# A change to a kernel

A Trainium2 kernel in raw Bass. Each change is traced through the code before it is run; then its result is given, and at the end why.

## The inputs

From the reference program:

~~~python
D_MODEL = 1024
BATCH = 1
SEQ = 1024
DEPTH = 1
DEC_BATCH = 1
DEC_SEQ = 64
PAST_LEN = 256
CHUNK = 64
HEAD_DIM = 64
QBLOCK = 128
EPS = 1e-6
A_HEADS = 4
B_HEADS = 4
B_KV_HEADS = 2
B_WINDOW = 128
B_PREV_CHUNKS = B_WINDOW // CHUNK
C_HEADS = 4
C_QK_DIM = HEAD_DIM // 2
D_HEADS = 4
D_PREV_CHUNKS = 8
D_BAND = D_PREV_CHUNKS * CHUNK
D_REL_CLIP = 128
T5_BUCKETS = 32
T5_MAX_DIST = 128
T5_HEADS = B_HEADS + C_HEADS
FFN_HIDDEN = -(-8 * D_MODEL // (3 * 256)) * 256
IN_SPLITS = (A_HEADS * HEAD_DIM, A_HEADS * HEAD_DIM, A_HEADS * HEAD_DIM,
             B_HEADS * HEAD_DIM, B_KV_HEADS * HEAD_DIM, B_KV_HEADS * HEAD_DIM,
             C_HEADS * HEAD_DIM, C_HEADS * HEAD_DIM, C_HEADS * HEAD_DIM,
             D_HEADS * HEAD_DIM, D_HEADS * HEAD_DIM, D_HEADS * HEAD_DIM)
IN_WIDTH = sum(IN_SPLITS)
MIX_WIDTH = (A_HEADS + B_HEADS + C_HEADS + D_HEADS) * HEAD_DIM
kernel_name = 'hybrid_stream_encoder_step'
F32 = jnp.float32
_drawn_inputs = setup_inputs
def setup_inputs(seed: int = 0) -> dict:
    key = jax.random.key(seed)
    ks = jax.random.split(key, 20)
    nrm = jax.random.normal
    lb = min(B_WINDOW, PAST_LEN)
    ld = min(D_BAND, PAST_LEN)
    return {
        'x_prompt': nrm(ks[0], (BATCH, SEQ, D_MODEL), F32),
        'x_sample': nrm(ks[1], (DEC_BATCH, DEC_SEQ, D_MODEL), F32),
        'cache_a_kv': nrm(ks[2], (DEPTH, DEC_BATCH, PAST_LEN, 2, A_HEADS, HEAD_DIM), F32),
        'cache_b_kv': nrm(ks[3], (DEPTH, DEC_BATCH, lb, 2, B_KV_HEADS, HEAD_DIM), F32),
        'cache_c_kv': nrm(ks[4], (DEPTH, DEC_BATCH, PAST_LEN, 2, C_HEADS, HEAD_DIM), F32),
        'cache_d_kv': nrm(ks[5], (DEPTH, DEC_BATCH, ld, 2, D_HEADS, HEAD_DIM), F32),
        'norm_attn_g': 1.0 + 0.02 * nrm(ks[6], (DEPTH, D_MODEL), F32),
        'w_in': nrm(ks[7], (DEPTH, D_MODEL, IN_WIDTH), F32) * D_MODEL ** -0.5,
        'w_out': nrm(ks[8], (DEPTH, MIX_WIDTH, D_MODEL), F32) * MIX_WIDTH ** -0.5,
        'b_sinks': 0.5 * nrm(ks[9], (DEPTH, B_HEADS), F32),
        'c_lambda': 0.1 * nrm(ks[10], (DEPTH, 4, C_QK_DIM), F32),
        'c_subln_g': 1.0 + 0.02 * nrm(ks[11], (DEPTH, HEAD_DIM), F32),
        'd_rel_bias': 0.1 * nrm(ks[12], (DEPTH, 2 * D_REL_CLIP + 1, D_HEADS), F32),
        't5_bias': 0.1 * nrm(ks[13], (T5_BUCKETS, T5_HEADS), F32),
        'norm_ffn_g': 1.0 + 0.02 * nrm(ks[14], (DEPTH, D_MODEL), F32),
        'w_gate': nrm(ks[15], (DEPTH, D_MODEL, FFN_HIDDEN), F32) * D_MODEL ** -0.5,
        'w_up': nrm(ks[16], (DEPTH, D_MODEL, FFN_HIDDEN), F32) * D_MODEL ** -0.5,
        'w_down': nrm(ks[17], (DEPTH, FFN_HIDDEN, D_MODEL), F32) * FFN_HIDDEN ** -0.5,
        'final_norm_g': 1.0 + 0.02 * nrm(ks[18], (D_MODEL,), F32),
    }
def setup_inputs(seed=0):
    import zlib
    import numpy as np
    out = dict(_drawn_inputs(seed))
    spreads = {}
    factors = {'norm_attn_g': 2.732,
     'b_sinks': 64.0,
     'c_lambda': 5.618,
     'c_subln_g': 6.926,
     'd_rel_bias': 8.0,
     'norm_ffn_g': 4.244,
     'final_norm_g': 8.433,
     'cache_a_kv': 2.687}
    for name, (base, spread) in spreads.items():
        noise = np.random.default_rng([zlib.crc32(name.encode()), seed]).standard_normal(out[name].shape)
        drawn = base * np.exp(spread * noise) if base else spread * noise
        out[name] = __import__('jax').numpy.asarray(drawn.astype(out[name].dtype))
    for name, factor in factors.items():
        out[name] = (out[name] * factor).astype(out[name].dtype)
    return out
~~~

## The kernel

This version passes the check below. Parts that the changes do not touch are left out, as marked.

~~~python
from contextlib import ExitStack
import numpy as np
import concourse.bass as bass
from concourse import mybir
F32 = mybir.dt.float32
F32R = mybir.dt.float32r
ALU = mybir.AluOpType
ACT = mybir.ActivationFunctionType
AX = mybir.AxisListType.X
P = 128
D_MODEL = 1024
SEQ = 1024
DEC = 64
PAST = 256
ROWS = SEQ + DEC
NT = 9
ND = D_MODEL // P
IN_WIDTH = 2816
NIN = IN_WIDTH // P
FFN = 2816
NF = FFN // P
CHUNKS = [(0, 384), (384, 384), (768, 320)]
EPS = 1e-6
NEG = -1e30
LAM_INIT = 0.2
STRIP = 384
QT = {"A": 0, "B": 6, "C": 10, "D": 16}
KTILE = {"A": 2, "B": 8, "C": 12, "D": 18}
K_TILES = [2, 3, 8, 12, 13, 18, 19]
V_TILES = [4, 5, 9, 14, 15, 20, 21]
KC = {"A": 0, "B": 2, "C": 3, "D": 5}
ROW_OFF = {"A": 0, "B": 256, "C": 384, "D": 640}
KV_W = 896
O_TILES = [0, 1, 6, 7, 10, 11, 16, 17]
REACH = {"A": 99, "B": 1, "C": 99, "D": 4}
SAMPLE = 8
def rows_of(j):
    return P if j < NT - 1 else DEC
# ... lines 39 to 56 left out
    def key_width(self, b):
        return P if b < self.past else self.last_w
def plan_jobs():
    jobs, units = [], []
    for mixer in "ABCD":
        for i in range(NT):
            for head in range(4):
                unit = []
                for part in range(2 if mixer == "C" else 1):
                    jobs.append(Job(len(jobs), mixer, i, head, part))
                    unit.append(jobs[-1])
                units.append(unit)
    return jobs, units
def build(nc, x_prompt, x_sample, cache_a, cache_b, cache_c, cache_d, norm_attn_g, w_in, w_out,
# ... lines 71 to 74 left out
    NJ, NU = len(jobs), len(units)
# ... lines 76 to 79 left out
    def unit_at(r):
        return ends.get(r)
    def block_at(r):
        u = unit_at(r)
        return u if u is not None and units[u][0].head == 3 else None
    T_LAG, PV_LAG, NORM_LAG, OT_LAG = 2, 3, 4, 5
# ... lines 86 to 97 left out
    with ExitStack() as ctx:
        def sem(name):
            return ctx.enter_context(nc.semaphore(name))
        def sb(name, shape, dt=F32, to=None):
            return (to or ctx).enter_context(nc.sbuf_tensor(name, shape, dt))
        acc = ctx.enter_context(nc.psum_tensor("acc", [P, 8 * 512], F32))
        def bank(b, width=512, rows=P, at=0):
            return acc[0:rows, b * 512 + at:b * 512 + at + width]
        ident = sb("ident", [P, P])
# ... lines 107 to 143 left out
        hT = sb("hT", [P, NIN, ROWS], F32, r2)
# ... lines 145 to 167 left out
        bias_early = sb("bias_early", [P, 12, 2 * P], F32, p1)
        p1.close()
        K_SLOTS = 6
# ... lines 171 to 177 left out
        o_rows = sb("o_rows", [P, 2, 256], F32, p3)
        probs_e = sb("probs_e", [P, 2, D_MODEL], F32, p3)
        oT_one = sb("oT_one", [64, 2, P], F32, p3)
        p3.close()
        p4 = ExitStack()
        wo_hi = sb("wo_hi", [P, ND, D_MODEL], F32R, p4)
        p4.close()
        dn_hi = sb("dn_hi", [P, 2, D_MODEL], F32R)
        dn_lo = sb("dn_lo", [P, 2, D_MODEL], F32R)
        ffn_raw = sb("ffn_raw", [P, 6, D_MODEL], F32)
        RAW = [4, 5, 0, 1, 2, 3]
        x_in = [hT[:, 13 + j, 0:D_MODEL] for j in range(NT)]
        xs1 = [hT[:, 9 + s, 0:D_MODEL] for s in range(3)]
        xg1 = [hT[:, (8, 12)[s // 2], 512 * (s % 2):512 * (s % 2) + 512] for s in range(4)]
        select = [hT[:, 1 + c, 0:STRIP] for c in range(4)]
        strips = hT[0:4, 2:5, STRIP:2 * STRIP]
        flip = hT[:, 1, STRIP:STRIP + P]
        table = hT[:, 1, 512:544].rearrange("p (c h) -> p c h", c=4)
        hankel = [hT[:, 5 + g, 0:D_MODEL] for g in range(3)]
        SELECT_ROWS = (32, P, P, 1)
        prob_slot = [hT[:, 9, 0:D_MODEL], probs_x[:], probs_e[:, 0, :], probs_e[:, 1, :]]
        keep_scan = [hT[:, 4, 0:D_MODEL + 1], hT[:, 5, 0:D_MODEL + 1]]
        pt_hi = [hT_r[:, 14 + s, 0:D_MODEL].rearrange("p (b q) -> p b q", q=P) for s in range(2)]
        pt_lo = [hT_r[:, 20 + s, 0:D_MODEL].rearrange("p (b q) -> p b q", q=P) for s in range(2)]
        WO_TILE = [2, 3, 4, 5, 8, 12, 0, 1]
        EARLY_WO = 6
        wo_raw = [hT[:, t, 0:D_MODEL] for t in WO_TILE]
        wo_lo = [hT_r[:, t, 0:D_MODEL] for t in WO_TILE]
        xs2 = hT[:, 10:12, 0:D_MODEL]
        xg2 = hT[:, 9, 0:D_MODEL].rearrange("p (s n) -> p s n", s=2)
        consts_in = sem("consts_in")
        x_loaded = [sem(f"x_loaded{j}") for j in range(NT)]
        ident_ready = sem("ident_ready")
        consts_ready = sem("consts_ready")
        sq_done = sem("sq_done")
        ms_done = sem("ms_done")
        rstd_ready = sem("rstd_ready")
        xs_ready = sem("xs_ready")
        xt_ready = sem("xt_ready")
# ... lines 217 to 222 left out
        proj_ready = sem("proj_ready")
        proj_copied = sem("proj_copied")
# ... lines 225 to 230 left out
        hankel_in = sem("hankel_in")
        flipped = sem("flipped")
# ... lines 233 to 240 left out
        bias_copied = sem("bias_copied")
# ... lines 242 to 304 left out
        def x_dram(j):
            return xp[j] if j < NT - 1 else xsm
# ... lines 307 to 318 left out
        def kv_target(m, j):
            if j == NT - 1:
                t = kv_sample[m]
                return t[t.shape[0] - DEC:t.shape[0]]
            t = kv_prompt[m]
            at = j * P - (SEQ - t.shape[0])
            return t[at:at + P] if at >= 0 else None
        N_KROW = [sum(kv_target(m, j) is not None for m in "ABCD") for j in range(NT)]
        block = ctx.enter_context(nc.Block())
        N_CACHE = 7
        prep = []
        n_eng = {"act": 0, "dve": 0}
        def add_prep(kind, info, engine):
            prep.append((kind, info, engine, n_eng[engine]))
            n_eng[engine] += 1
        def add_rows(kind, tiles):
            for j in range(NT):
                add_prep(kind, (j, 0, tiles[:4]), "act")
                add_prep(kind, (j, 4, tiles[4:]), "dve")
# ... lines 338 to 340 left out
        V_PREP = len(prep)
        add_rows("v", V_TILES)
        def wait_prep(eng, n):
            _, _, engine, index = prep[n]
            eng.wait_ge(prep_act if engine == "act" else prep_dve, index + 1)
        def copy_prep(eng, copy, n, kind, info, done):
            eng.wait_ge(prep_ready, n + 1)
            if kind == "c":
                b, lo, hi = info
                copy(kT_cache[:, lo:hi, b * P:(b + 1) * P],
                     bank(n % 4, P * (hi - lo)).rearrange("p (k n) -> p k n", n=P)).then_inc(done, 1)
                return
            j, at, tiles = info
# ... lines 354 to 356 left out
            dst = k_rows[0:rows, j % K_SLOTS] if kind == "k" else v_rows[0:rows, j]
            copy(dst[:, at * P:at * P + w], bank(n % 4, w, rows)).then_inc(done, 1)
        def qk_parts(m):
            t, k, c = QT[m], KTILE[m], KC[m]
            def cut(at, to):
                cols = slice(at, to)
                parts = [(hT[:, t + i, cols], q_hi[:, i, cols], hT_r[:, t + i, cols]) for i in range(2)]
                if m == "B":
                    return parts + [(hT[:, k, cols], k_hi[:, 0, cols], hT_r[:, k, cols]),
                                    (kT_swap[:, cols], k_hi[:, 1, cols], kT_swap_r[:, cols])]
                return parts + [(hT[:, k + i, cols], k_hi[:, i, cols], hT_r[:, k + i, cols]) for i in range(2)]
# ... lines 368 to 372 left out
        def v_parts(m):
            w, at = width[m], ROW_OFF[m]
            old = slice(1, 2) if m == "B" else slice(0, 2)
            new = [(v_rows[:, x:y, at:at + w], v_hi[:, x:y, 0:w], v_rows_r[:, x:y, at:at + w])
                   for x, y in ((0, EARLY_BLOCKS), (EARLY_BLOCKS, 5), (5, NT - 1))]
            return new + [
                    (v_rows[0:DEC, NT - 1, at:at + w], v_hi[0:DEC, NT - 1, 0:w], v_rows_r[0:DEC, NT - 1, at:at + w]),
                    (v_cache[:, old, at:at + w], v_hi[:, NT + old.start:NT + 2, 0:w], v_cache_r[:, old, at:at + w])]
        OUT_SPLITS = [("o", e, c) for e in range(2) for c in range(3)] + [("o", e, 0) for e in range(2, ND)]
        OUT_SPLITS += [("w", e, None) for e in range(ND)]
        OUT_SPLITS += [("o", e, c) for c in (1, 2) for e in range(2, ND)]
        CHUNK_SPLITS = [12, 18, 24]
        EARLY_BLOCKS = 2
        EARLY_ROWS = EARLY_BLOCKS * P
        QK_PARTS, QK_EARLY = 10, 4
        V_PARTS, V_EARLY = 5, 1
        V_ROUND = 2
# ... lines 390 to 404 left out
        def wait_weights(eng, u):
            mixer = units[u][0].mixer
            if mixer == "A":
                eng.wait_ge(weights_ready, u + 1)
            elif mixer == "C":
                eng.wait_ge(combined, u + 1 - first_unit["C"])
            else:
                eng.wait_ge(exp_done, units[u][-1].n + 1)
# ... lines 413 to 418 left out
        def slot_free(eng, n):
            if n >= 4:
                eng.wait_ge(batch_ready, last_batch_of_unit[unit_of[n - 4]] + 1)
        @block.sync
        def _(sp):
            def load_x(j):
                sp.dma_start(x_in[j][0:rows_of(j)], x_dram(j)).then_inc(x_loaded[j], 16)
            def load_win(s):
                sp.dma_start(win_raw[:, s], win_v[:, :, s * P:(s + 1) * P]).then_inc(win_loaded[s], 16)
            load_x(0)
            sp.dma_start(gain_attn[:], norm_attn_g.rearrange("l (d p) -> p (l d)", p=P),
                         allow_slow_non_contiguous=True).then_inc(consts_in, 16)
            load_x(1)
            load_x(2)
            sp.dma_start(table[0:32, 0], t5_bias).then_inc(select_in, 16)
            rel = d_rel_bias.rearrange("l r h -> (l r) h")
            for c, n in ((0, P), (1, P), (2, 1)):
                sp.dma_start(table[0:n, 1 + c, 0:4], rel[c * P:c * P + n]).then_inc(select_in, 16)
            for c, n in enumerate(SELECT_ROWS):
                sp.dma_start(select[c][0:n], bias_select[c, 0:n]).then_inc(select_in, 16)
            load_win(0)
            for j in range(3, NT):
                load_x(j)
            load_win(1)
            sp.dma_start(gain_ffn[:], norm_ffn_g.rearrange("l (d p) -> p (l d)", p=P),
                         allow_slow_non_contiguous=True).then_inc(consts_in, 16)
            sp.dma_start(sinks[:], bass.AP(b_sinks.tensor, 0, [[0, P], [1, 4]])).then_inc(consts_in, 16)
            sp.dma_start(subln[:], bass.AP(c_subln_g.tensor, 0, [[0, P], [1, 64]])).then_inc(consts_in, 16)
            sp.dma_start(lam_in[:], bass.AP(c_lambda.tensor, 0, [[0, P], [1, 128]])).then_inc(consts_in, 16)
            sp.wait_ge(strip_copied, 3)
            sp.dma_start(strips_dram, strips).then_inc(strips_out, 16)
            sp.wait_ge(strips_out, 16)
            for g in range(3):
                sp.dma_start(hankel[g].rearrange("p (h n) -> p h n", h=4),
                             bass.AP(strips_dram.tensor, g * STRIP, [[1, P], [3 * STRIP, 4], [1, 2 * P]]))\
                    .then_inc(hankel_in, 16)
            def cached(which, kv, done):
                for m in "ABCD":
                    for b in range(2):
                        if m == "B" and b == 0:
                            continue
                        rows = cache_v[m][0:P] if m == "B" else cache_v[m][b * P:(b + 1) * P]
                        at = ROW_OFF[m]
                        sp.dma_start(which[:, b, at:at + width[m]], rows[:, kv]).then_inc(done, 16)
            cached(k_cache, 0, cache_in)
            for m in "BD":
# ... lines 465 to 481 left out
            for m in "ABCD":
# ... lines 483 to 489 left out
                if m == "A":
                    cached(v_cache, 1, vcache_in)
                    for a, b in ((0, 64), (64, 0)):
                        sp.dma_start(kT_swap[a:a + 64, 0:ROWS], hT[b:b + 64, KTILE["B"], :]).then_inc(swap_in, 16)
                        sp.dma_start(kT_swap[a:a + 64, ROWS:ROWS + P], kT_cache[b:b + 64, KC["B"], P:2 * P])\
                            .then_inc(swap_in, 16)
# ... lines 496 to 507 left out
            def load_ffn(i, s):
                if s < 4:
                    src = (wg_v, wu_v)[s % 2][:, :, bass.ds((i * 2 + s // 2) * P, P)]
                    dst = ffn_raw[:, RAW[s]].rearrange("p (d n) -> p d n", n=P)
                else:
                    src = wd_v[bass.ds((i * 2 + (s - 4)) * P, P), :]
                    dst = ffn_raw[:, RAW[s]]
                sp.dma_start(dst, src).then_inc(raw_loaded[s], 16)
            for s in range(2):
                load_ffn(0, s)
# ... lines 518 to 539 left out
        def _(pe):
            def split_product(out, a_hi, a_lo, b_hi, b_lo, first, last):
                pe.matmul(out, a_hi, b_hi, start=first, stop=False)
                pe.matmul(out, a_hi, b_lo, start=False, stop=False)
                return pe.matmul(out, a_lo, b_hi, start=False, stop=last)
            def turn_x(xs, ready, used, done, base):
                def tile(j):
                    n = rows_of(j)
                    pe.wait_ge(ready, j + 1)
                    for half in range(2):
                        t = 2 * j + half
                        if t >= 4:
                            pe.wait_ge(used, t - 3)
                        for q in range(4):
                            d = 4 * half + q
                            mm = pe.transpose(bank(base + t % 4, n, at=q * P),
                                              xs(j)[0:n, d * P:(d + 1) * P], ident[0:n, 0:n])
                        mm.then_inc(done, 1)
                return tile
            pe.wait_ge(ident_ready, 2)
            first_turn = turn_x(lambda j: xs1[j % 3], xs_ready, xg_ready, xt_ready, 0)
            def project(u_done, s, first, chunks=range(3)):
                pe.wait_ge(win_split, u_done + (s + 1))
                for c in chunks:
                    at, n = CHUNKS[c]
                    if first and s == 0:
                        pe.wait_ge(xlo_ready, (6, 12, 18)[c])
                    if not (first and s == 0):
                        pe.wait_ge(proj_copied, u_done * 3 + (3 * s + c - 2))
                    out = bank(4 + c, n)
                    for d in range(ND):
                        mm = split_product(out, win_hi[:, s, d], win_lo[:, s, d],
                                           xhi[:, d, at:at + n], xlo[:, d, at:at + n], d == 0, d == ND - 1)
                    mm.then_inc(proj_ready, 1)
            def strip(g):
                if g:
                    pe.wait_ge(strip_copied, g)
                for c in ((0,), (0,), (1, 2, 3))[g]:
                    n = SELECT_ROWS[c]
                    mm = pe.matmul(bank(7, STRIP, 4), table[0:n, c, (0, 4, 0)[g]:(4, 8, 4)[g]], select[c][0:n],
                                   start=c < 2, stop=c in (0, 3))
                mm.then_inc(strip_ready, 1)
            def flip_bias(k):
                if k:
                    pe.wait_ge(bias_copied, k)
                pe.matmul(bank(7), flip, hankel[k // 2][:, 512 * (k % 2):512 * (k % 2) + 512],
                          start=True, stop=True).then_inc(flipped, 1)
            for j in range(3):
                first_turn(j)
            pe.wait_ge(select_in, 16 * 8)
            strip(0)
            first_turn(3)
            strip(1)
            project(0, 0, True, [0])
            first_turn(4)
            strip(2)
            first_turn(5)
            first_turn(6)
            project(0, 0, True, [1])
            pe.wait_ge(flip_ready, 2)
            pe.wait_ge(hankel_in, 48)
            flip_bias(0)
            first_turn(7)
            flip_bias(1)
            first_turn(8)
            flip_bias(2)
            project(0, 0, True, [2])
            for k in range(3, 6):
                flip_bias(k)
            project(0, 1, True)
            with pe.Fori(1, NIN // 2) as i:
                for s in range(2):
                    project(i * 2, s, False)
            pe.wait_ge(proj_copied, 3 * NIN)
            for n, (kind, info, _, _) in enumerate(prep):
                if n >= 4:
                    wait_prep(pe, n - 4)
                if kind in "kv":
                    j, _, tiles = info
                    for t, tile in enumerate(tiles):
                        mm = pe.transpose(bank(n % 4, P, rows_of(j), t * P),
                                          hT[:, tile, j * P:j * P + rows_of(j)], ident[:])
                else:
                    b, lo, hi = info
# ... lines 624 to 696 left out
            def turn_value(u):
                n = units[u][0].rows
                pe.wait_ge(oT_copied, u + 1)
                pe.transpose(bank(6 + u % 2, 64, n, 256), oT_one[:, u % 2, 0:n], ident[0:64, 0:64])\
                    .then_inc(oT_turned, 1)
            def turn_out(u):
                job = units[u][0]
                n = batches[("o", u)]
                pe.wait_ge(out_done, u + 1)
                pe.wait_ge(batch_copied, n - 1)
                for t in range(2):
                    mm = pe.transpose(bank(4 + n % 2, job.rows, at=t * P),
                                      o_rows[0:job.rows, (u // 4) % 2, t * P:(t + 1) * P],
                                      ident[0:job.rows, 0:job.rows])
                mm.then_inc(batch_ready, 1)
# ... lines 712 to 777 left out
        def batch_parts(u, b):
            job, n = units[u][0], batches[("p", u, b)]
            lo, hi = 4 * b, min(4 * b + 4, job.blocks)
            src = bank(4 + n % 2).rearrange("p (t q) -> p t q", q=P)
            if job.i != SAMPLE:
                return [(src[:, 0:hi - lo], (slice(None), slice(lo, hi)))]
            parts = [(src[:, 0:hi - 1 - lo, 0:DEC], (slice(None), slice(lo, hi - 1), slice(0, DEC)))]
            return parts + [(src[0:DEC, hi - 1 - lo, 0:DEC], (slice(0, DEC), hi - 1, slice(0, DEC)))]
        @block.scalar
        def _(act):
            def square(j, src, junk, col, done):
                n = rows_of(j)
                act.activation(junk[0:n], src[0:n], ACT.Square, accum_out=sumsq[0:n, col:col + 1])\
                    .then_inc(done, 1)
            def high_part(t, src, dst, ready, done):
                act.wait_ge(ready, t + 1)
                n = rows_of(t // 2)
                half = t % 2
                j = t // 2
                act.copy(dst[:, 4 * half:4 * half + 4, j * P:j * P + n],
                         src.rearrange("p (q n) -> p q n", n=P)[:, :, 0:n]).then_inc(done, 1)
            def copy_bias(k):
                act.wait_ge(flipped, k + 1)
                act.copy(bias_early[:, 2 * k:2 * k + 2], bank(7).rearrange("p (h n) -> p h n", n=2 * P))\
                    .then_inc(bias_copied, 1)
            for j in range(NT + 1):
                if j < NT:
                    act.wait_ge(x_loaded[j], 16)
                    if j >= 3:
                        act.wait_ge(xt_ready, 2 * (j - 2))
                    square(j, x_in[j], xs1[j % 3], j, sq_done)
                if j:
                    for t in (2 * j - 2, 2 * j - 1):
                        high_part(t, xg1[t % 4], xhi, xg_ready, xhi_ready)
                if j >= 7:
                    copy_bias(j - 7)
            def copy_proj(u, s):
                for c, (at, n) in enumerate(CHUNKS):
                    act.wait_ge(proj_ready, u * 3 + (c + 1))
                    act.activation(hT[:, bass.ds(u, 1), at:at + n], bank(4 + c, n).rearrange("p (o n) -> p o n", o=1),
                                   ACT.Identity, scale=evac_scale[:, bass.ds(u, 1)]).then_inc(proj_copied, 1)
            act.wait_ge(consts_ready, 2)
            copy_proj(0, 0)
            for k in range(3, 6):
                copy_bias(k)
            with act.Fori(1, NIN) as u:
                copy_proj(u, 0)
            act.wait_ge(lam_step, 2)
            act.activation(lam[:, 2:4], lam[:, 0:2], ACT.Exp).then_inc(lam_exp, 1)
            for n, (kind, info, engine, _) in enumerate(prep):
                if engine == "act":
                    copy_prep(act, act.copy, n, kind, info, prep_act)
            def probabilities(job):
                slot_free(act, job.n)
                w, n = job.width, job.rows
                src = acc[0:n, 2 * (job.n % 2) * 512:2 * (job.n % 2) * 512 + w]
                dst = prob_slot[job.n % 4][0:n, 0:w]
                if job.mixer == "A":
                    act.wait_ge(scores_ready, job.n + 1)
                    act.activation(dst, src, ACT.Sigmoid).then_inc(exp_done, 1)
                else:
                    if job.mixer == "B":
# ... lines 840 to 845 left out
            def high_qk(m, at, to):
                if at == 0:
                    if m != "A":
                        act.wait_ge(scores_ready, first_job[m])
                    if m == "B":
                        act.wait_ge(swap_in, 64)
                for src, high, _ in qk_parts(m)[at:to]:
                    act.copy(high, src).then_inc(qk_hi_ready, 1)
            def high_v(m, at, to):
                if at == 0:
                    if m != "A":
                        act.wait_ge(pv_done, first_unit[m])
                    act.wait_ge(vrow_out[m], 16 * sum(kv_target(m, j) is not None for j in range(NT)))
                    act.wait_ge(vcache_in, 16 * N_CACHE)
                for src, high, _ in v_parts(m)[at:to]:
                    act.copy(high, src).then_inc(v_hi_ready, 1)
            act.wait_ge(prep_dve, n_eng["dve"])
            act.wait_ge(bias_moved, 1)
            for slot in range(K_SLOTS):
                act.wait_ge(krow_out[slot], 16 * sum(N_KROW[slot::K_SLOTS]))
            for r in range(rounds):
# ... lines 867 to 869 left out
                if u is not None:
                    n = units[u][0].rows
                    act.wait_ge(pv_done, u + 1)
                    if u >= 2:
                        act.wait_ge(oT_turned, u - 1)
                    act.copy(oT_one[:, u % 2, 0:n], bank(6 + u % 2, n, 64)).then_inc(oT_copied, 1)
                if r < NJ and jobs[r].mixer == "A":
                    probabilities(jobs[r])
# ... lines 878 to 890 left out
            for kind, e, c in OUT_SPLITS:
                if kind == "o":
                    at, n = CHUNKS[c]
                    act.copy(ohi[:, e, at:at + n], hT[:, O_TILES[e], at:at + n]).then_inc(o_hi_ready, 1)
                else:
                    act.wait_ge(wo_loaded[e], 16)
                    act.copy(wo_hi[:, e], wo_raw[e]).then_inc(wo_hi_ready, 1)
            for j in range(NT + 1):
                if j < NT:
# ... lines 900 to 906 left out
            def ffn(i, first, last):
                for q in range(6):
                    at, n = CHUNKS[q % 3]
                    act.wait_ge(gu_ready, i * 6 + (q + 1))
                    if not (first and q < 2):
                        act.wait_ge(prod_done, i * 6 + (q - 1))
                    act.activation(silu[:, q % 2, 0:n], bank(2 * (q % 2), n), ACT.Silu).then_inc(silu_done, 1)
                    act.wait_ge(prod_done, i * 6 + (q + 1))
                    if not first:
                        act.wait_ge(down_ready, i * 18)
                    act.copy(h_hi[:, q // 3, at:at + n], prod[:, q % 2, 0:n]).then_inc(h_hi_ready, 1)
            act.wait_ge(xlo2_ready, 2 * NT)
            ffn(0, True, False)
            with act.Fori(1, NF // 2) as i:
                ffn(i, False, False)
            for j in range(NT):
                act.wait_ge(y_added, 18 * (NF // 2 - 1) + 2 * j + 2)
                if j:
                    act.wait_ge(sq3_done, j)
                square(j, x1[:, j], sq_junk, 2 * NT + j, sq3_done)
        @block.vector
        def _(dve):
            steps = [0]
            def step(ins):
                steps[0] += 1
                ins.then_inc(vec_step, 1)
                dve.wait_ge(vec_step, steps[0])
            def scale_rows(j, src, dst, ready, col, done):
                n = rows_of(j)
                dve.wait_ge(ready, j + 1)
                dve.tensor_scalar(dst[0:n], src[0:n], rstd[0:n, col:col + 1], None, ALU.mult).then_inc(done, 1)
            def gain(t, base, gains, dst, slots, ready, lo_ready, done):
                n, half = rows_of(t // 2), t % 2
                dve.wait_ge(ready, t + 1)
                if t >= slots:
                    dve.wait_ge(lo_ready, t - slots + 1)
                src = bank(base + t % 4).rearrange("p (q n) -> p q n", n=P)[:, :, 0:n]
                g = gains[:, 4 * half:4 * half + 4].rearrange("p (q o) -> p q o", o=1).to_broadcast([P, 4, n])
                dve.tensor_tensor(dst.rearrange("p (q n) -> p q n", n=P)[:, :, 0:n], src, g, ALU.mult)\
                    .then_inc(done, 1)
            def split_raw(raw, hi, lo, hi_sem, hi_count, done):
                dve.tensor_copy(hi, raw).then_inc(hi_sem, 1)
                dve.wait_ge(hi_sem, hi_count)
                dve.tensor_tensor(lo, raw, hi.bitcast(F32), ALU.subtract).then_inc(done, 1)
            dve.memset(evac_scale[:], 1.0).then_inc(consts_ready, 1)
            dve.wait_ge(consts_ready, 1)
# ... lines 953 to 955 left out
            def copy_strip(g):
                dve.wait_ge(strip_ready, g + 1)
                src = bank(7, STRIP, 4)
                if g == 0:
                    dve.tensor_scalar(strips[:, g], src, -1.0, None, ALU.mult).then_inc(strip_copied, 1)
                    return
                step(dve.tensor_copy(c_var[0:4, g:g + 1], bank(7, 1, 4)))
                dve.tensor_scalar(strips[:, g], src, c_var[0:4, g:g + 1], -1.0, ALU.subtract, ALU.mult)\
                    .then_inc(strip_copied, 1)
            def split_win(u, s, first):
                dve.wait_ge(win_loaded[s], (u - s) * 8 + 16)
                if not first:
                    dve.wait_ge(proj_ready, u * 3 - 3)
                split_raw(win_raw[:, s], win_hi[:, s], win_lo[:, s], win_hi_ready, u + 1, win_split)
            for j in range(NT + 1):
                if j < NT:
                    scale_rows(j, x_in[j], xs1[j % 3], rstd_ready, j, xs_ready)
                if j:
                    for t in (2 * j - 2, 2 * j - 1):
                        gain(t, 0, gain_attn, xg1[t % 4], 4, xt_ready, xlo_ready, xg_ready)
                if j in (3, 4, 5):
                    copy_strip(j - 3)
                if j in (2, 6):
                    split_win(j // 4, j // 4, True)
            with dve.Fori(1, NIN // 2) as i:
                for s in range(2):
                    split_win(i * 2 + s, s, False)
            dve.wait_ge(consts_in, 80)
            for k in range(2):
# ... lines 985 to 1018 left out
            def scan(job):
                n, w = job.rows, job.width
                dve.wait_ge(keep_masked, job.n + 1)
                if job.n >= 2:
                    dve.wait_ge(weights_ready, job.n - 1)
                k = prob_slot[job.n % 4][0:n, 0:w]
                out = keep_scan[job.n % 2][0:n, D_MODEL - w:D_MODEL]
                dve.tensor_tensor_scan(out[:, ::-1], k[:, ::-1], k[:, ::-1], 1.0, ALU.mult, ALU.bypass)\
                    .then_inc(keep_scanned, 1)
            def combine(u):
                a, b = units[u]
                n = a.rows
                dve.wait_ge(exp_done, b.n + 1)
                step(dve.reciprocal(row_inv[0:n, a.n:b.n + 1], row_sum[0:n, a.n:b.n + 1]))
                step(dve.tensor_scalar(row_inv[0:n, b.n:b.n + 1], row_inv[0:n, b.n:b.n + 1],
                                       row_sum[0:n, a.n:a.n + 1], lam[0:n, 5:6], ALU.mult, ALU.mult))
                e0 = prob_slot[a.n % 4][0:n, 0:a.width]
                e1 = prob_slot[b.n % 4][0:n, 0:a.width]
                dve.scalar_tensor_tensor(e0, e1, row_inv[0:n, b.n:b.n + 1], e0, ALU.mult, ALU.add)\
                    .then_inc(combined, 1)
            def output(u):
# ... lines 1040 to 1045 left out
                if job.mixer == "A":
                    dve.wait_ge(oT_turned, u + 1)
                    dve.tensor_copy(dst, src).then_inc(out_done, 1)
                    return
                if job.mixer in "BD":
# ... lines 1051 to 1053 left out
                if job.mixer in "BD":
                    dve.tensor_scalar(dst, src, inv, None, ALU.mult).then_inc(out_done, 1)
                    return
                step(dve.tensor_scalar(dst, src, inv, None, ALU.mult))
# ... lines 1058 to 1064 left out
            def sq_small(n):
                return hT[0:n, 9, D_MODEL:D_MODEL + 64]
            def low_qk(m, at, to):
                for i, (src, high, low) in enumerate(qk_parts(m)[at:to], at):
                    dve.wait_ge(qk_hi_ready, QK_PARTS * "ABCD".index(m) + i + 1)
                    dve.tensor_tensor(low, src, high.bitcast(F32), ALU.subtract).then_inc(qk_split, 1)
            def low_v(m, at, to):
                for i, (src, high, low) in enumerate(v_parts(m)[at:to], at):
                    dve.wait_ge(v_hi_ready, V_PARTS * "ABCD".index(m) + i + 1)
                    dve.tensor_tensor(low, src, high.bitcast(F32), ALU.subtract).then_inc(v_split, 1)
# ... lines 1075 to 1112 left out
            def split_gu(i, s):
                dve.wait_ge(raw_loaded[s], i * 16 + 16)
                split_raw(ffn_raw[:, RAW[s]].rearrange("p (d n) -> p d n", n=P), gu_hi[:, s], gu_lo[:, s],
                          gu_hi_ready, i * 4 + (s + 1), gu_split)
            def split_dn(i, s):
                dve.wait_ge(raw_loaded[4 + s], i * 16 + 16)
                split_raw(ffn_raw[:, RAW[4 + s]], dn_hi[:, s], dn_lo[:, s], dn_hi_ready, i * 2 + (s + 1), dn_split)
            for j in range(NT + 1):
                if j < NT:
                    n = rows_of(j)
                    dve.wait_ge(x1_loaded[j], 16)
                    for half in range(2):
# ... lines 1125 to 1129 left out
                        part = x1[0:n, j, 512 * half:512 * half + 512]
                        dve.tensor_tensor(part, bank(t % 4, 512, n), part, ALU.add).then_inc(x1_added, 1)
                    scale_rows(j, x1[:, j], xs2[:, j % 2], rstd2_ready, NT + j, xs2_ready)
                if j:
                    for t in (2 * j - 2, 2 * j - 1):
                        gain(t, 4, gain_ffn, xg2[:, t % 2], 2, xt2_ready, xlo2_ready, xg2_ready)
            def final(j):
                n = rows_of(j)
                dve.wait_ge(rstd3_ready, j + 1)
                if j == 0:
                    dve.wait_ge(gain_fin_in, 16)
                if j >= 2:
                    dve.wait_ge(y_stored[j % 2], 16 * (j // 2))
                dve.scalar_tensor_tensor(y_out[0:n, j % 2], x1[0:n, j], rstd[0:n, 2 * NT + j:2 * NT + j + 1],
                                         gain_fin[0:n], ALU.mult, ALU.mult).then_inc(y_ready, 1)
            def ffn(i, first, last):
# ... lines 1146 to 1158 left out
                for j in range(NT):
                    n = rows_of(j)
                    for half in range(2):
# ... lines 1162 to 1165 left out
                        part = x1[0:n, j, 512 * half:512 * half + 512]
                        dve.tensor_tensor(part, bank(4 + m % 4, 512, n), part, ALU.add).then_inc(y_added, 1)
                    if j in (1, 3) and not last:
                        split_gu(i + 1, 2 + j // 2)
# ... lines 1170 to 1184 left out
        def _(pool):
# ... lines 1186 to 1190 left out
            pool.wait_ge(ident_ready, 3)
            pool.memset(flip, 0.0).then_inc(flip_ready, 1)
            pool.wait_ge(flip_ready, 1)
            pool.affine_select(out=flip, in_=flip, compare_op=ALU.not_equal, fill=1.0, base=1 - P,
                               pattern=[[1, P]], channel_multiplier=1).then_inc(flip_ready, 1)
            def inverse_root(j, base, sq, ms, done):
                n = rows_of(j)
                c = slice(base + j, base + j + 1)
                pool.wait_ge(sq, j + 1)
                pool.tensor_scalar(meansq[0:n, c], sumsq[0:n, c], 1.0 / D_MODEL, EPS, ALU.mult, ALU.add)\
                    .then_inc(ms, 1)
                pool.wait_ge(ms, j + 1)
                pool.tensor_tensor(rstd[0:n, c], meansq[0:n, c], minus_half[0:n, 0:1], ALU.pow).then_inc(done, 1)
            def low_part(t, src, hi, lo, hi_ready, done):
                n, half, j = rows_of(t // 2), t % 2, t // 2
                pool.wait_ge(hi_ready, t + 1)
                to = (slice(None), slice(4 * half, 4 * half + 4), slice(j * P, j * P + n))
                pool.tensor_tensor(lo[to], src.rearrange("p (q n) -> p q n", n=P)[:, :, 0:n],
                                   hi[to].bitcast(F32), ALU.subtract).then_inc(done, 1)
            for j in range(NT + 1):
                if j < NT:
                    inverse_root(j, 0, sq_done, ms_done, rstd_ready)
                if j:
                    for t in (2 * j - 2, 2 * j - 1):
                        low_part(t, xg1[t % 4], xhi, xlo, xhi_ready, xlo_ready)
            pool.wait_ge(bias_copied, 6)
            pool.wait_ge(proj_ready, 3 * NIN)
            pool.tensor_copy(bias[:], bias_early[:]).then_inc(bias_moved, 1)
            pool.wait_ge(bias_moved, 1)
            pool.memset(bias[0:64, :, P + 64:2 * P], -NEG).then_inc(bias_ready, 1)
            pool.memset(bias[64:P, 0:4, 0:64], -NEG).then_inc(bias_ready, 1)
            pool.wait_ge(bias_ready, 2)
            for r in range(rounds):
                if r < NJ and jobs[r].mixer == "A":
                    job = jobs[r]
                    n = job.rows
# ... lines 1227 to 1230 left out
                if 1 <= r <= NJ and jobs[r - 1].mixer == "A":
# ... lines 1232 to 1235 left out
                    pool.tensor_tensor(prob_slot[(r - 1) % 4][0:n, 0:w], scan[:, D_MODEL - w + 1:D_MODEL + 1],
                                       scan[:, D_MODEL - w:D_MODEL], ALU.subtract).then_inc(weights_ready, 1)
            for u, unit in enumerate(units):
                if unit[0].mixer == "C":
# ... lines 1240 to 1254 left out
def t5_buckets(rel):
    n = np.abs(rel)
    f = np.float32
    large = 8 + (np.log(np.maximum(n, 1).astype(f) / f(8)) / f(np.log(16.0)) * f(8)).astype(np.int32)
    return (rel > 0) * 16 + np.where(n < 8, n, np.minimum(large, 15))
def selection():
    rel = np.arange(STRIP - 1) - 255
    out = np.zeros((4, 128, STRIP), np.float32)
    cols = np.arange(STRIP - 1)
    out[0, t5_buckets(rel), cols] = 1.0
    row = np.clip(-rel, -128, 128) + 128
    out[1 + row // 128, row % 128, cols] = 1.0
    return out
_INS = ['x_prompt', 'x_sample', 'cache_a_kv', 'cache_b_kv', 'cache_c_kv', 'cache_d_kv', 'norm_attn_g', 'w_in',
        'w_out', 'b_sinks', 'c_lambda', 'c_subln_g', 'd_rel_bias', 't5_bias', 'norm_ffn_g', 'w_gate', 'w_up',
        'w_down', 'final_norm_g']
_OUTS = [(1, 1024, 1024), (1, 64, 1024), (1, 1, 1024, 2, 4, 64), (1, 1, 128, 2, 2, 64), (1, 1, 1024, 2, 4, 64),
         (1, 1, 512, 2, 4, 64), (1, 1, 64, 2, 4, 64), (1, 1, 128, 2, 2, 64), (1, 1, 64, 2, 4, 64),
         (1, 1, 256, 2, 4, 64)]
def kernel(**inputs):
# ... lines 1275 to 1280 left out
    for name in _INS:
        a = _np.ascontiguousarray(inputs[name])
        arrays[f"in_{name}_dram"] = a
        args.append(nc.dram_tensor(f"in_{name}_dram", a.shape, _mybir.dt.from_np(a.dtype), kind="ExternalInput").ap())
    a = selection()
    arrays["in_select_dram"] = a
    args.append(nc.dram_tensor("in_select_dram", a.shape, _mybir.dt.from_np(a.dtype), kind="ExternalInput").ap())
    args.append(nc.dram_tensor("strips_dram", (4, 3, STRIP), _mybir.dt.float32, kind="Internal").ap())
    for i, shape in enumerate(_OUTS):
        args.append(nc.dram_tensor(f"out_{i}_dram", shape, _mybir.dt.float32, kind="ExternalOutput").ap())
# ... lines 1291 to 1294 left out
~~~

## The check

Each version is built for the chip and then run in the instruction-level simulator with its race detector on. The run must end, and the outputs must be finite and agree with the reference within bounds. A version can fail by a data race, a semaphore race, a deadlock, NaN or inf, wrong values, a read of memory that it has not written, or a refusal by the build. The simulator fills memory that was never written with NaN and refuses most reads of bytes that still belong to an earlier tile.

## Change 1, to the kernel above

~~~diff
--- before.py
+++ after.py
@@ -189,12 +189,14 @@
         x_in = [hT[:, 13 + j, 0:D_MODEL] for j in range(NT)]
         xs1 = [hT[:, 9 + s, 0:D_MODEL] for s in range(3)]
         xg1 = [hT[:, (8, 12)[s // 2], 512 * (s % 2):512 * (s % 2) + 512] for s in range(4)]
+        squares = hT[:, 0, 0:D_MODEL]
         select = [hT[:, 1 + c, 0:STRIP] for c in range(4)]
         strips = hT[0:4, 2:5, STRIP:2 * STRIP]
         flip = hT[:, 1, STRIP:STRIP + P]
         table = hT[:, 1, 512:544].rearrange("p (c h) -> p c h", c=4)
         hankel = [hT[:, 5 + g, 0:D_MODEL] for g in range(3)]
         SELECT_ROWS = (32, P, P, 1)
+        FLIP_BANK = (7, 0, 1, 2, 3, 7)
         prob_slot = [hT[:, 9, 0:D_MODEL], probs_x[:], probs_e[:, 0, :], probs_e[:, 1, :]]
         keep_scan = [hT[:, 4, 0:D_MODEL + 1], hT[:, 5, 0:D_MODEL + 1]]
         pt_hi = [hT_r[:, 14 + s, 0:D_MODEL].rearrange("p (b q) -> p b q", q=P) for s in range(2)]
@@ -580,9 +582,9 @@
                                    start=c < 2, stop=c in (0, 3))
                 mm.then_inc(strip_ready, 1)
             def flip_bias(k):
-                if k:
-                    pe.wait_ge(bias_copied, k)
-                pe.matmul(bank(7), flip, hankel[k // 2][:, 512 * (k % 2):512 * (k % 2) + 512],
+                if k == 5:
+                    pe.wait_ge(bias_copied, 1)
+                pe.matmul(bank(FLIP_BANK[k]), flip, hankel[k // 2][:, 512 * (k % 2):512 * (k % 2) + 512],
                           start=True, stop=True).then_inc(flipped, 1)
             for j in range(3):
                 first_turn(j)
@@ -596,17 +598,14 @@
             first_turn(5)
             first_turn(6)
             project(0, 0, True, [1])
+            first_turn(7)
+            first_turn(8)
+            project(0, 0, True, [2])
+            project(0, 1, True)
             pe.wait_ge(flip_ready, 2)
             pe.wait_ge(hankel_in, 48)
-            flip_bias(0)
-            first_turn(7)
-            flip_bias(1)
-            first_turn(8)
-            flip_bias(2)
-            project(0, 0, True, [2])
-            for k in range(3, 6):
+            for k in range(6):
                 flip_bias(k)
-            project(0, 1, True)
             with pe.Fori(1, NIN // 2) as i:
                 for s in range(2):
                     project(i * 2, s, False)
@@ -798,19 +797,17 @@
                          src.rearrange("p (q n) -> p q n", n=P)[:, :, 0:n]).then_inc(done, 1)
             def copy_bias(k):
                 act.wait_ge(flipped, k + 1)
-                act.copy(bias_early[:, 2 * k:2 * k + 2], bank(7).rearrange("p (h n) -> p h n", n=2 * P))\
+                act.copy(bias_early[:, 2 * k:2 * k + 2], bank(FLIP_BANK[k]).rearrange("p (h n) -> p h n", n=2 * P))\
                     .then_inc(bias_copied, 1)
-            for j in range(NT + 1):
+            for j in range(NT + 2):
                 if j < NT:
                     act.wait_ge(x_loaded[j], 16)
-                    if j >= 3:
-                        act.wait_ge(xt_ready, 2 * (j - 2))
-                    square(j, x_in[j], xs1[j % 3], j, sq_done)
-                if j:
-                    for t in (2 * j - 2, 2 * j - 1):
+                    if j:
+                        act.wait_ge(sq_done, j)
+                    square(j, x_in[j], squares, j, sq_done)
+                if j >= 2:
+                    for t in (2 * j - 4, 2 * j - 3):
                         high_part(t, xg1[t % 4], xhi, xg_ready, xhi_ready)
-                if j >= 7:
-                    copy_bias(j - 7)
             def copy_proj(u, s):
                 for c, (at, n) in enumerate(CHUNKS):
                     act.wait_ge(proj_ready, u * 3 + (c + 1))
@@ -818,9 +815,10 @@
                                    ACT.Identity, scale=evac_scale[:, bass.ds(u, 1)]).then_inc(proj_copied, 1)
             act.wait_ge(consts_ready, 2)
             copy_proj(0, 0)
-            for k in range(3, 6):
+            copy_proj(1, 0)
+            for k in range(6):
                 copy_bias(k)
-            with act.Fori(1, NIN) as u:
+            with act.Fori(2, NIN) as u:
                 copy_proj(u, 0)
             act.wait_ge(lam_step, 2)
             act.activation(lam[:, 2:4], lam[:, 0:2], ACT.Exp).then_inc(lam_exp, 1)
@@ -931,8 +929,10 @@
                 steps[0] += 1
                 ins.then_inc(vec_step, 1)
                 dve.wait_ge(vec_step, steps[0])
-            def scale_rows(j, src, dst, ready, col, done):
+            def scale_rows(j, src, dst, ready, col, done, turned=None):
                 n = rows_of(j)
+                if turned is not None and j >= 3:
+                    dve.wait_ge(turned, 2 * (j - 2))
                 dve.wait_ge(ready, j + 1)
                 dve.tensor_scalar(dst[0:n], src[0:n], rstd[0:n, col:col + 1], None, ALU.mult).then_inc(done, 1)
             def gain(t, base, gains, dst, slots, ready, lo_ready, done):
@@ -969,7 +969,7 @@
                 split_raw(win_raw[:, s], win_hi[:, s], win_lo[:, s], win_hi_ready, u + 1, win_split)
             for j in range(NT + 1):
                 if j < NT:
-                    scale_rows(j, x_in[j], xs1[j % 3], rstd_ready, j, xs_ready)
+                    scale_rows(j, x_in[j], xs1[j % 3], rstd_ready, j, xs_ready, xt_ready)
                 if j:
                     for t in (2 * j - 2, 2 * j - 1):
                         gain(t, 0, gain_attn, xg1[t % 4], 4, xt_ready, xlo_ready, xg_ready)
@@ -1207,11 +1207,11 @@
                 to = (slice(None), slice(4 * half, 4 * half + 4), slice(j * P, j * P + n))
                 pool.tensor_tensor(lo[to], src.rearrange("p (q n) -> p q n", n=P)[:, :, 0:n],
                                    hi[to].bitcast(F32), ALU.subtract).then_inc(done, 1)
-            for j in range(NT + 1):
+            for j in range(NT + 2):
                 if j < NT:
                     inverse_root(j, 0, sq_done, ms_done, rstd_ready)
-                if j:
-                    for t in (2 * j - 2, 2 * j - 1):
+                if j >= 2:
+                    for t in (2 * j - 4, 2 * j - 3):
                         low_part(t, xg1[t % 4], xhi, xlo, xhi_ready, xlo_ready)
             pool.wait_ge(bias_copied, 6)
             pool.wait_ge(proj_ready, 3 * NIN)
~~~

### Trace

1. The diff, hunk by hunk.
- Hunk 1 adds `squares = hT[:, 0, 0:D_MODEL]` and `FLIP_BANK = (7, 0, 1, 2, 3, 7)`.
- Hunk 2: `flip_bias(k)` writes `bank(FLIP_BANK[k])` and waits on `bias_copied >= 1` only for k == 5.
- Hunk 3: the PE order becomes turns 7 and 8, `project(0,0,[2])`, `project(0,1)`, the `flip_ready` and `hankel_in` waits, then six flips.
- Hunk 4: `copy_bias` reads `FLIP_BANK[k]`. The ACT loop runs to j = 10, squares into `squares` after `sq_done >= j`, drops the `xt_ready` wait and the in-loop `copy_bias`, and lags `high_part` by two.
- Hunk 5: ACT runs `copy_proj(0)`, `copy_proj(1)`, six `copy_bias`, then `Fori(2, NIN)`.
- Hunks 6 and 7: `scale_rows` waits on `xt_ready >= 2*(j-2)` for j >= 3 in the first norm.
- Hunk 8: Pool lags `low_part` by two.

2. The `squares` buffer. Nothing printed reads it. Square j waits on `sq_done >= j`, the completion of square j-1, so the writes are ordered. Other early names lie in tiles 1 to 21, none in tile 0. The next writer of tile 0 is `copy_proj(0)`, which waits on `proj_ready >= 1, 2, 3`. Chunk 0 (columns 0:384) waits only on `proj_ready >= 1`, which needs `xlo_ready >= 6`. Is square 8 complete by then in the order known to ACT? ACT runs `high_part(17)` earlier, after `xg_ready >= 18`. That follows gain 17, `xt_ready >= 18`, turn 8, `xs_ready >= 9`, `rstd_ready >= 9` and `sq_done >= 9`. The chain orders all nine squares before the first projection copy.

3. `xs1[j % 3]`. The slot is now written only by `scale_rows(j)`. For j = 3 it waits `xt_ready >= 2` (both halves of turn 0, slot 0); j = 5 waits 6 (turn 2, slot 2); j = 8 waits 12 (turn 5, slot 2). Each overwrite follows the last reader of its slot.

4. Deadlock in the lagged pipeline? DVE iteration j runs scale(j), then gains 2j-2 and 2j-1, which need `xlo_ready >= t-3`, that is lows up to 2j-5 (tile j-3). Pool issues the lows of tile j-3 in its iteration j-1, after root(j-1), and they need highs from ACT iteration j-1, which need gains of tile j-3 from DVE iteration j-2. ACT iteration j squares j and then waits for gains of tile j-2 (DVE iteration j-1), which needs scale(j-1), root(j-1) and turn j-2. All point backwards. PE turn j needs `xg_ready >= 2j-2`, gains of tile j-2, from DVE iteration j-1.
- `project(0,0,[0])` stands after turn 3 and strip 1, needing lows 0 to 5: Pool iteration 4, ACT iteration 4, gains 4 and 5 from DVE iteration 3. Root(4) needs square 4, after ACT iteration 3. Turn 4 is not needed. `win_split >= 1` comes at DVE j = 2.
- `project(0,0,[1])` after turn 6 needs lows to 11: Pool and ACT iteration 7, DVE iteration 6, turn 5. DVE iteration 6 needs root(6) and lows to 7 (Pool iteration 5). It passes.
- `project(0,0,[2])` after turn 8 needs lows to 17: Pool iteration 10, ACT iteration 10, DVE iteration 9, which needs lows to 13 (Pool iteration 8). It passes.
No cycle exists here.

5. `project(0,1)` waits `proj_copied >= 1, 2, 3`, given by `copy_proj(0)` straight after the ACT loop. ACT then needs `proj_ready >= 4, 5, 6`, then `flipped >= 1..6`. Flip 5 waits for `copy_bias(0)`, which needs `copy_proj(1)` done and `flipped >= 1`; both precede flip 5. The PE loop at i = 1, s = 0 waits `proj_copied >= 6 + c - 2` = 4, 5, 6, supplied by `copy_proj(1)`. Totals stay 66 and 6.

6. PSUM banks 0 to 3 for flips 1 to 4. Last readers are gains 16 (bank 0), 17 (bank 1), 14 (bank 2), 15 (bank 3). PE waited `xlo_ready >= 18` in `project(0,0,[2])`; low 17 follows high 17, which waited `xg_ready >= 18`. All gains are complete. The next writers are the prep transposes after `proj_copied >= 66`, from ACT instructions behind the bias copies; `proj_copied >= 7` onward counts ACT completions later in a queue the Trainium skill, "PSUM — Partial Sum Buffer", calls strict FIFO. Bank 7: flip 0 follows `hankel_in >= 48`, behind `strip_copied >= 3`; flip 5 follows `bias_copied >= 1`. These banks are closed.

7. SBUF operands of the moved flips. `flip = hT[:, 1, STRIP:STRIP + P]` is tile 1, columns 384:512. `copy_proj(u)` writes `hT[:, u, at:at + n]` for all three chunks; for u = 1 and c = 1 that is tile 1, columns 384:768, which covers `flip`. In the passing version all six flips were issued before `project(0, 1, True)`, so `proj_ready >= 5`, carried by a later matmul, implied the flips had finished, matmuls completing in program order by the Trainium skill, "TensorE: Matmul & The Clock Gate". Now the flips come after `project(0, 1, True)`. ACT `copy_proj(1)` chunk 1 waits only `act.wait_ge(proj_ready, u * 3 + (c + 1))` = 5 and writes over `flip`. PE `flip_bias(0)` waits only on `flip_ready >= 2` and `hankel_in >= 48`, both unrelated to `proj_copied`. PE's last wait on `proj_copied` before the flips is 3, covering only u = 0. Does anything order the ACT write against the PE reads of `flip` in flips 0 to 4? ACT waits on `flipped` only after `copy_proj(1, 0)`. Nothing does: a write and reads of the same SBUF bytes are unordered. Flip 5 waits `bias_copied >= 1`, which follows `copy_proj(1)`, so it surely reads projection values in place of the anti-identity matrix; heads 10 and 11 of `bias_early` are wrong on every schedule.

8. The rest of tiles 1 to 7. `select` and `table` in tile 1 are read by the strips, issued before `project(0,0,[1])`, so `proj_ready >= 4` covers them. `hankel` in tiles 5 to 7 is overwritten by `copy_proj(5..7)` after `copy_bias(5)` waited `flipped >= 6`. `strips` in tiles 2 to 4 left by DMA before `hankel_in`, and `copy_proj(2)` follows the flips. `xg1` and `xs1` tiles 8 to 12 are finished by `xlo_ready >= 18`.

9. Forecast. The pipeline re-lagging, the `squares` buffer and the bank spread all close. The fault is step 7: the ACT write of `hT[:, 1, 384:768]` and the PE reads of `flip` share no ordering on any schedule, and the race detector should meet this during the first projections, before the wrong bias from flip 5 could show as wrong output. A data race is expected.

Verdict before the run: it fails with a data race (chance of passing: 3 in 100).

### Result

The version failed with a data race.

~~~text
RaceCondition: Single-core race (core 0)
READ(hT) without proper synchronization with prior op WRITE(hT) which is Activation instruction #32, but this READ is only synchronized with Activation instructions through #30.
Prior Instruction I-6742 : ACT Activation wait:S[proj_ready]>=5 out=[dt.float32@hT_set+1472:[[23936, 128], [1, 384]]] in=[dt.float32@acc_set+2560:[[4096, 128], [1, 384]], 0, dt.float32@evac_scale_set+1:[[22, 128], [1, 1]], 0] func=ActivationFunctionType.Identity  update:S[proj_copied]++1
Current Instruction I-618 :  PE Matmult wait:S[hankel_in]>=48 out=[dt.float32@acc_set+3584:[[4096, 128], [1, 512]]] in=[dt.float32@hT_set+5440:[[23936, 128], [1, 512]], dt.float32@hT_set+1472:[[23936, 128], [1, 128]]] start_tensor_calc=True stop_tensor_calc=True tile_size=(128, 128) tile_position=(0, 0)  update:S[flipped]++1
~~~

## Trying a fix

Step 7 of the trace found this. I-6742 is `copy_proj(1)` chunk 1, waiting `proj_ready` >= 5 and writing from `hT` offset 1472 = 1088 + 384. I-618 is `flip_bias(0)`, waiting `hankel_in` >= 48 and reading `flip` at 1472, ordered only through Activation #30, not #32.

~~~diff
--- before.py
+++ after.py
@@ -193,5 +193,5 @@
         select = [hT[:, 1 + c, 0:STRIP] for c in range(4)]
         strips = hT[0:4, 2:5, STRIP:2 * STRIP]
-        flip = hT[:, 1, STRIP:STRIP + P]
+        flip = hT[:, 2, 2 * STRIP:2 * STRIP + P]
         table = hT[:, 1, 512:544].rearrange("p (c h) -> p c h", c=4)
         hankel = [hT[:, 5 + g, 0:D_MODEL] for g in range(3)]
~~~

`flip` moves to tile 2, columns 768:896, beside `select[1]` (0:384) and row 0 of the strips (384:768). Its next printed writer is `copy_proj(2)`, which follows `copy_bias(5)` and `flipped` >= 6. The new order of flips and projections stays, and no count changes. The space ends below 1088. What remains is a left-out early user of those columns, or a fault hidden behind this one in the lagged pipeline or banks; both look unlikely. Chance of passing: 90 in 100.

The patched version passed the check.

The pass confirms that tile 2, columns 768:896, is a safe home for `flip` in the simulator; the patched version was not run on a chip. The patch cures the fault, adds no wait and gives up no part of the change. The same columns of tile 3 or 4 look equally free in the printed lines. "row 0 of the strips" is wrong: `strips[:, 0]` is strip 0, on partitions 0 to 3. The forecast left open a guess about early users in left-out lines.

## Why change 1 failed

The rule, from the message and the Trainium skill, "Trainium Architecture — The Big Picture": engines run in parallel and are ordered only by semaphores. Before the change all flips preceded `project(0, 1, True)`, so the wait of `copy_proj(1)` on that projection's matmuls also covered their reads of `flip`.

A chip would be harmed too: flip 5 follows `copy_proj(1, 0)` through `bias_copied >= 1` and multiplies by projection values (not run).

The trace in hindsight. The forecast was right. Step 7 decided it: it named `flip`, chunk 1 of `copy_proj(1)`, the wait of 5 and flip 0. Step 8 is loose in one place: `select` spans tiles 1 to 4, not tile 1 alone; its cover by `proj_ready` still holds. Step 9 is too broad: its "share no ordering on any schedule" fits flips 0 to 4, while the read of flip 5 is ordered after the write, as step 7 says. The patched version keeps the same lags, order and banks, and the simulator met none of the faults that steps 2 to 6 rule out.

To carry over. When a matmul is moved later past a projection, list every scratch alias it reads inside the projection's output buffer, and check that the evacuation writing those columns is ordered after that matmul. If it is not, add that order or place the alias where the next writer already comes later.
